# A change to a kernel

A Trainium2 kernel in Tile. Each change is traced through the code before it is run; then its result is given, and at the end why.

## The inputs

From the reference program:

~~~python
D_MODEL = 1024
BATCH = 1
SEQ = 1024
DEPTH = 1
GRID_W = 64
HEAD_DIM = 64
N_Q_HEADS = 8
N_KV_HEADS = 2
GQA_GROUP = N_Q_HEADS // N_KV_HEADS
ATTN_WIDTH = N_Q_HEADS * HEAD_DIM
KV_WIDTH = N_KV_HEADS * HEAD_DIM
Q_BLOCK = 128
AXIAL_DIM = HEAD_DIM // 2
ROPE_THETA = 10000.0
CHUNK = 128
N_GROUPS = 8
GMLP_WIDTH = 512
GROUP_DIM = GMLP_WIDTH // N_GROUPS
N_BRANCHES = 2
EPS = 1e-6
IN_SIZES = (ATTN_WIDTH, KV_WIDTH, KV_WIDTH, ATTN_WIDTH,
            GMLP_WIDTH, GMLP_WIDTH, GMLP_WIDTH, N_BRANCHES * D_MODEL)
IN_WIDTH = sum(IN_SIZES)
IN_SPLITS = tuple(int(s) for s in np.cumsum(IN_SIZES)[:-1])
kernel_name = "hybrid_gqa_axialrope_gmlp_gated_merge"
_drawn_inputs = setup_inputs
def setup_inputs(seed: int = 0) -> dict:
    key = jax.random.key(seed)
    ks = jax.random.split(key, 16)
    L = DEPTH
    nrm = lambda k, shape, fan: jax.random.normal(k, shape, jnp.float32) * (fan ** -0.5)
    return {
        "x": jax.random.normal(ks[0], (BATCH, SEQ, D_MODEL), jnp.float32),
        "norm_gain": 1.0 + 0.05 * jax.random.normal(ks[1], (L, D_MODEL), jnp.float32),
        "w_in": nrm(ks[2], (L, D_MODEL, IN_WIDTH), D_MODEL),
        "q_gain": 1.0 + 0.05 * jax.random.normal(ks[3], (L, HEAD_DIM), jnp.float32),
        "k_gain": 1.0 + 0.05 * jax.random.normal(ks[4], (L, HEAD_DIM), jnp.float32),
        "w_proj_attn": nrm(ks[5], (L, ATTN_WIDTH, D_MODEL), ATTN_WIDTH),
        "ln_v_gain": 1.0 + 0.05 * jax.random.normal(ks[6], (L, GMLP_WIDTH), jnp.float32),
        "ln_v_bias": 0.02 * jax.random.normal(ks[7], (L, GMLP_WIDTH), jnp.float32),
        "w_spatial": nrm(ks[8], (L, N_GROUPS, CHUNK, CHUNK), CHUNK),
        "b_spatial": 1.0 + 0.05 * jax.random.normal(ks[9], (L, N_GROUPS, CHUNK), jnp.float32),
        "w_proj_gmlp": nrm(ks[10], (L, GMLP_WIDTH, D_MODEL), GMLP_WIDTH),
        "b_merge": 0.02 * jax.random.normal(ks[11], (L, N_BRANCHES, D_MODEL), jnp.float32),
        "w_out": nrm(ks[12], (L, D_MODEL, D_MODEL), D_MODEL),
        "final_gain": 1.0 + 0.05 * jax.random.normal(ks[13], (D_MODEL,), jnp.float32),
    }
def setup_inputs(seed=0):
    import zlib
    import numpy as np
    out = dict(_drawn_inputs(seed))
    spreads = {}
    factors = {'q_gain': 8.0,
     'k_gain': 8.0,
     'w_proj_attn': 3.203,
     'ln_v_gain': 5.473,
     'ln_v_bias': 29.435,
     'b_spatial': 5.721,
     'b_merge': 8.0}
    for name, (base, spread) in spreads.items():
        noise = np.random.default_rng([zlib.crc32(name.encode()), seed]).standard_normal(out[name].shape)
        drawn = base * np.exp(spread * noise) if base else spread * noise
        out[name] = __import__('jax').numpy.asarray(drawn.astype(out[name].dtype))
    for name, factor in factors.items():
        out[name] = (out[name] * factor).astype(out[name].dtype)
    return out
~~~

## The kernel

This version passes the check below.

~~~python
import math
from contextlib import ExitStack
import concourse.bass as bass
import concourse.tile as tile
from concourse import mybir
from concourse.masks import make_identity
from concourse._compat import with_exitstack
F32 = mybir.dt.float32
F32R = mybir.dt.float32r
F16 = mybir.dt.float16
AF = mybir.ActivationFunctionType
ALU = mybir.AluOpType
AX = mybir.AxisListType
P = 128
NT = 8
D = 1024
EPS = 1e-6
PSCALE = 32768.0
GELU_C = math.sqrt(2.0 / math.pi)
W_VIN, W_Q, W_KV, W_TR, W_PROJ, W_OUT = 0, 4, 8, 10, 38, 46
C_GAIN, C_BM, C_LNG, C_LNB, C_BSP, C_QG, C_QGS, C_KG, C_KGS, C_COS, C_SIN, C_END = (
    0, 8, 24, 28, 32, 544, 608, 672, 736, 800, 1312, 1824)
@with_exitstack
def hybrid_block_kernel(
    ctx: ExitStack,
    tc: tile.TileContext,
    x: bass.AP,
    xT: bass.AP,
    wall: bass.AP,
    cst: bass.AP,
    fgr: bass.AP,
    wsp: bass.AP,
    out: bass.AP,
):
    nc = tc.nc
    act, dve, pool, pe = nc.scalar, nc.vector, nc.gpsimd, nc.tensor
    sb = ctx.enter_context(tc.tile_pool(name="sb", bufs=1))
    ps = ctx.enter_context(tc.tile_pool(name="ps", bufs=1, space=bass.MemoryType.PSUM))
    BUFS = {"xh": 8, "xl": 8, "T16": 3, "P": 2, "p16": 2, "ptr": 4, "og": 2, "rB": 1}
    def t4(tag, name, dt=F32, shape=(P, 1024)):
        return sb.tile(list(shape), dt, tag=tag, bufs=BUFS[tag], name=name)
    def t2(name, dt=F32):
        return sb.tile([P, 512], dt, tag="t2", bufs=4, name=name)
    def t8(tag, bufs, name, dt=F32R):
        return sb.tile([P, 2, 1024], dt, tag=tag, bufs=bufs, name=name)
    def small(name, n=1):
        return sb.tile([P, n], F32, tag=f"sm{n}", bufs=8 if n == 1 else 3, name=name)
    def const(shape, name, dt=F32):
        return sb.tile(shape, dt, tag=name, bufs=1, name=name)
    def ps_s(name):
        return ps.tile([P, 1024], F32, tag="S", bufs=2, name=name)
    def ps_o(name):
        return ps.tile([P, 512], F32, tag="o", bufs=2, name=name)
    def ps_z(name):
        return ps.tile([P, 512], F32, tag="z", bufs=2, name=name)
    def ps_oz(i, name):
        return (ps_z if i % 2 else ps_o)(name)
    def H(h):
        return slice(512 * h, 512 * h + 512)
    def C(c):
        return slice(128 * c, 128 * c + 128)
    def heads(ap):
        return ap.rearrange("p (h d) -> p h d", d=64)
    mhalf = const([P, 16], "mhalf")
    dve.memset(mhalf, -0.5)
    warm = const([P, 1], "warm")
    act.activation(warm, mhalf[:, 0:1], AF.Exp)
    cs = const([P, C_BSP], "cs")
    gain = cs[:, C_GAIN:C_GAIN + 8]
    ident = const([P, P], "ident")
    make_identity(nc, ident)
    identr = const([P, P], "identr", F32R)
    dve.tensor_copy(identr, ident)
    ones = t2("ones")[:, 0:P]
    dve.memset(ones, 1.0)
    def hi_part(eng, hi, raw):
        if eng is pool:
            pool.tensor_scalar(out=hi, in0=raw, scalar1=1.0, scalar2=1.0, op0=ALU.mult, op1=ALU.mult)
        elif eng is act:
            act.copy(hi, raw)
        else:
            dve.tensor_copy(hi, raw)
    def split(hi, lo, raw, eng):
        hi_part(eng, hi, raw)
        dve.tensor_tensor(out=lo, in0=raw, in1=hi.bitcast(F32), op=ALU.subtract)
    def load_w(i, half):
        raw = sb.tile([P, 512], F32, tag="wraw", bufs=3, name=f"wraw{i}{half}")
        nc.sync.dma_start(out=raw, in_=wall[i, :, H(half)])
        return raw
    def stream_w(i, half):
        raw = load_w(i, half)
        hi = sb.tile([P, 512], F32R, tag="wh", bufs=3, name=f"wh{i}{half}")
        lo = sb.tile([P, 512], F32R, tag="wl", bufs=3, name=f"wl{i}{half}")
        split(hi, lo, raw, pool)
        return hi, lo
    def power_rstd(dst, ssq, n, inv):
        dve.tensor_scalar(out=dst, in0=ssq, scalar1=inv, scalar2=EPS, op0=ALU.mult, op1=ALU.add)
        pool.tensor_tensor(out=dst, in0=dst, in1=mhalf[:, 0:n], op=ALU.pow)
    xh, xl = [], []
    xsq = t4("rB", "xsq")
    def load_x(dt):
        raw = t4("T16", f"xraw{dt}")
        hi = t4("xh", f"xh{dt}", F32R)
        lo = t4("xl", f"xl{dt}", F32R)
        for r in ([H(0), H(1)] if dt == 0 else [slice(0, 1024)]):
            nc.sync.dma_start(out=raw[:, r], in_=xT[C(dt), r])
        if dt == 0:
            nc.scalar.dma_start(out=cs, in_=cst[:, 0:C_BSP])
        for r in ([H(0), H(1)] if dt == 0 else [slice(0, 1024)]):
            act.activation(hi[:, r], raw[:, r], AF.Copy, scale=gain[:, dt:dt + 1])
            dve.scalar_tensor_tensor(out=lo[:, r], in0=raw[:, r], scalar=gain[:, dt:dt + 1], in1=hi[:, r].bitcast(F32),
                                     op0=ALU.mult, op1=ALU.subtract)
        xh.append(hi)
        xl.append(lo)
        return raw
    def add_square(dt, raw):
        if dt == 0:
            act.activation(xsq, raw, AF.Square)
        else:
            sq = t4("og", f"xsq{dt}")
            act.activation(sq, raw, AF.Square)
            pool.tensor_tensor(out=xsq, in0=xsq, in1=sq, op=ALU.add)
    def mm3(o, ah, al, bh, bl, start, stop):
        pe.matmul(o, ah, bh, start=start, stop=False)
        pe.matmul(o, ah, bl, start=False, stop=False)
        pe.matmul(o, al, bh, start=False, stop=stop)
    kvb = [ps_oz(b, f"kv{b}") for b in range(4)]
    for i in range(4):
        for j in range(2):
            dt = 2 * i + j
            raw = load_x(dt)
            if j == 0:
                wh, wl = stream_w(W_KV + i // 2, i % 2)
            r = slice(256 * j, 256 * j + 256)
            for tt in range(NT):
                o = kvb[tt // 2][:, 256 * (tt % 2):256 * (tt % 2) + 256]
                mm3(o, xh[dt][:, C(tt)], xl[dt][:, C(tt)], wh[:, r], wl[:, r],
                    dt == 0 and tt % 2 == 0, dt == 7 and tt % 2 == 1)
            add_square(dt, raw)
    kn = t4("T16", "kn")
    vn = t4("T16", "vn")
    for b in range(4):
        src = kvb[b].rearrange("p (t e) -> p t e", e=256)
        r = slice(256 * b, 256 * b + 256)
        act.copy(kn[:, r].rearrange("p (t e) -> p t e", e=128), src[:, :, 0:128])
        dve.tensor_copy(vn[:, r].rearrange("p (t e) -> p t e", e=128), src[:, :, 128:256])
    def nat_weights(first, dts):
        ws = []
        for dt in dts:
            raw = load_w(first + dt // 2, dt % 2)
            if dt % 2 == 0:
                hi = t4("P" if dt < 4 else "p16", f"nh{first}{dt}", F32R)
                lo = t4("ptr", f"nl{first}{dt}", F32R)
            split(hi[:, H(dt % 2)], lo[:, H(dt % 2)], raw, pool)
            ws.append((hi[:, H(dt % 2)], lo[:, H(dt % 2)]))
        return ws
    def nat_group(name, g, ws):
        sp = ps_s(f"{name}{g}")
        for dt in range(8):
            for k in range(2):
                c = C(2 * g + k)
                mm3(sp[:, H(k)], xh[dt][:, c], xl[dt][:, c], ws[dt][0], ws[dt][1], dt == 0, dt == 7)
        return sp
    wq = nat_weights(W_Q, range(8))
    ssp = ps_z("ssx")
    for tt in range(NT):
        pe.matmul(ssp[:, 2 * tt:2 * tt + 2], xsq[:, C(tt)], ones[:, 0:2], start=True, stop=True)
    rstd = const([P, NT], "rstd")
    power_rstd(rstd, ssp[:, 0:16].rearrange("p (t k) -> p t k", k=2)[:, :, 0], NT, 1.0 / D)
    bmh = const([P, 16], "bmh")
    dve.tensor_scalar(out=bmh, in0=cs[:, C_BM:C_BM + 16], scalar1=0.5, scalar2=None, op0=ALU.mult)
    rstdh = const([P, NT], "rstdh")
    dve.tensor_scalar(out=rstdh, in0=rstd, scalar1=0.5, scalar2=None, op0=ALU.mult)
    rsq = const([P, NT], "rsq")
    dve.tensor_tensor(out=rsq, in0=rstd, in1=rstd, op=ALU.mult)
    tabs = sb.tile([P, 4, 1024], F32, tag="vm", bufs=1, name="tabs")
    nc.sync.dma_start(out=tabs[:, 0, :], in_=cst[:, C_COS:C_END])
    gq = t2("gq")
    nc.sync.dma_start(out=gq[:, 0:256], in_=cst[:, C_QG:C_QG + 256])
    dve.tensor_scalar(out=gq[:, 0:128], in0=gq[:, 0:128], scalar1=0.125, scalar2=None, op0=ALU.mult)
    for n, o in ((2, 128), (1, 0)):
        for half in range(2):
            pool.tensor_tensor(
                out=heads(tabs[:, n, H(half)]), in0=heads(tabs[:, 0, H(half)]),
                in1=gq[:, None, o + 64 * half:o + 64 * half + 64].broadcast_to([P, 8, 64]),
                op=ALU.mult)
    Aq, Bq = (heads(tabs[:, 1, H(i)]) for i in range(2))
    Ak, Bk = (heads(tabs[:, 2, H(i)]) for i in range(2))
    def head_norm(src, tmp, t0, n, name):
        act.activation(tmp, src, AF.Square)
        f = small(name, 16)
        f3 = f.rearrange("p (t h) -> p t h", t=n)
        bc = [P, n, 16 // n]
        dve.tensor_reduce(out=f, in_=heads(tmp), axis=AX.X, op=ALU.add)
        dve.tensor_tensor(out=f3, in0=f3, in1=rsq[:, t0:t0 + n, None].broadcast_to(bc), op=ALU.mult)
        power_rstd(f, f, 16, 1.0 / 64)
        dve.tensor_tensor(out=f3, in0=f3, in1=rstd[:, t0:t0 + n, None].broadcast_to(bc), op=ALU.mult)
        dve.tensor_tensor(out=heads(src), in0=heads(src), in1=f[:, :, None].broadcast_to([P, 16, 64]), op=ALU.mult)
    def rope(src, tmp, A, B, n, nh):
        for k in range(n if nh > 2 else nh):
            def pick(ap, shared):
                v = ap.rearrange("p (t h a b c) -> p t h a b c", t=n, h=nh, a=2, b=2)
                return v[:, k] if nh > 2 else v[:, :, k]
            s5, t5 = pick(src, False), pick(tmp, False)
            b5 = B.rearrange("p t (a b c) -> p t a b c", a=2, b=2)
            b5 = b5[:, k:k + 1] if nh > 2 else b5
            for b in range(2):
                pool.tensor_tensor(out=t5[:, :, :, b, :], in0=s5[:, :, :, 1 - b, :],
                                   in1=b5[:, :, :, b, :].broadcast_to([P, 8, 2, 16]), op=ALU.mult)
        s4 = src.rearrange("p (t h d) -> p t h d", t=n, h=nh)
        dve.tensor_tensor(out=s4, in0=s4, in1=A[:, :, None, :].broadcast_to([P, n, nh, 64]), op=ALU.mult)
        dve.tensor_tensor(out=src, in0=src, in1=tmp, op=ALU.add)
    vS = sb.tile([P, 8, 2, 128], F32R, tag="vS", bufs=1, name="vS")
    kT = sb.tile([P, 4, 1024], F32R, tag="kT", bufs=1, name="kT")
    v3 = vn.rearrange("p (t e) -> p t e", e=128)
    pool.tensor_tensor(out=v3, in0=v3, in1=rstd[:, :, None].broadcast_to([P, 8, 128]), op=ALU.mult)
    v4 = vn.rearrange("p (t h d) -> p t h d", h=2, d=64)
    act.copy(vS[:, :, :, 0:64], v4)
    dve.tensor_tensor(out=vS[:, :, :, 64:128], in0=v4, in1=vS[:, :, :, 0:64].bitcast(F32), op=ALU.subtract)
    ktmp = t4("T16", "ktmp")
    head_norm(kn, ktmp, 0, 8, "kf")
    rope(kn, ktmp, Ak, Bk, 8, 2)
    kr4 = kn.rearrange("p (t v d) -> p t v d", v=2, d=64)
    for tt in range(NT):
        kd = t2(f"kd{tt}", F32R).rearrange("p (v s e d) -> p v s e d", v=2, s=2, e=2)
        pt = ps_oz(tt, f"ktp{tt}").bitcast(F32R)
        for v in range(2):
            src = kr4[:, tt, v, None, :].broadcast_to([P, 2, 64])
            act.copy(kd[:, v, 0], src)
            dve.tensor_tensor(out=kd[:, v, 1], in0=src, in1=kd[:, v, 0].bitcast(F32), op=ALU.subtract)
            for s in range(2):
                pe.transpose(pt[:, C(2 * v + s)], kd[:, v, s].rearrange("p e d -> p (e d)"), identr)
        act.copy(kT[:, :, C(tt)], pt.bitcast(F32).rearrange("p (s k) -> p s k", k=128))
    rB = t4("rB", "rB")
    for hh in range(2):
        dg = t2(f"dg{hh}")
        for k in range(4):
            tt = 4 * hh + k
            dve.tensor_scalar(out=dg[:, C(k)], in0=ident, scalar1=rstdh[:, tt:tt + 1], scalar2=None, op0=ALU.mult)
        pt = ps_oz(hh, f"rb{hh}")
        pe.matmul(pt, ones, dg, start=True, stop=True)
        act.copy(rB[:, H(hh)], pt)
    qT = [t8("qT", 4, f"qT{j}") for j in range(4)]
    def q_post(g, qst):
        tmp = t4("T16", f"qtmp{g}")
        head_norm(qst, tmp, 2 * g, 2, f"qf{g}")
        rope(qst, tmp, Aq[:, 2 * g:2 * g + 2], Bq[:, 2 * g:2 * g + 2], 2, 8)
        q4 = qst.rearrange("p (t h d) -> p t h d", h=8, d=64)
        for k in range(2):
            tt = 2 * g + k
            for hh in range(2):
                qs = t2(f"qs{tt}{hh}", F32R).rearrange("p (h d) -> p h d", d=128)
                src = q4[:, k, 4 * hh:4 * hh + 4, :]
                act.copy(qs[:, :, 0:64], src)
                dve.tensor_tensor(out=qs[:, :, 64:128], in0=src, in1=qs[:, :, 0:64].bitcast(F32), op=ALU.subtract)
                pt = ps_oz(hh, f"qtp{tt}{hh}").bitcast(F32R)
                for h in range(4):
                    pe.transpose(pt[:, C(h)], qs[:, h, :], identr)
                for i in range(2):
                    act.copy(qT[2 * hh + i][:, :, C(tt)],
                             pt[:, 256 * i:256 * i + 256].bitcast(F32).rearrange("p (h t) -> p h t", t=128))
    qsts = {}
    for g in range(4):
        sp = nat_group("q", g, wq)
        qsts[g] = t4("og", f"qst{g}")
        act.copy(qsts[g], sp)
        if g:
            q_post(g - 1, qsts[g - 1])
    wv = nat_weights(W_VIN, range(8))
    wsh = t4("og", "wsh", F32R)
    wsl = t4("og", "wsl", F32R)
    wsr = []
    for h in range(2):
        raw = sb.tile([P, 512], F32, tag="wraw", bufs=3, name=f"wspr{h}")
        wsr.append(raw)
        nc.sync.dma_start(out=raw, in_=wsp[:, H(h)])
        split(wsh[:, H(h)], wsl[:, H(h)], raw, pool)
    bsp = t2("bsp")
    nc.sync.dma_start(out=bsp, in_=cst[:, C_BSP:C_BSP + 512])
    bterm = const([P, 4, 128], "bterm")
    for h in range(2):
        pt = ps_oz(h, f"wsum{h}")
        pe.matmul(pt, ones, wsr[h], start=True, stop=True)
        for t in (2 * h, 2 * h + 1):
            for g2 in range(2):
                rows = slice(64 * g2, 64 * g2 + 64)
                dve.scalar_tensor_tensor(
                    out=bterm[rows, t, :], in0=pt[rows, C(2 * (t % 2) + g2)], scalar=cs[rows, C_LNB + t:C_LNB + t + 1],
                    in1=bsp[rows, C(t)], op0=ALU.mult, op1=ALU.add)
    def gelu_of_half(w, t):
        act.activation(t, w, AF.Square, scale=2.0)
        pool.tensor_scalar(out=t, in0=t, scalar1=0.044715, scalar2=1.0, op0=ALU.mult, op1=ALU.add)
        pool.tensor_tensor(out=t, in0=t, in1=w, op=ALU.mult)
        act.activation(t, t, AF.Tanh, scale=2.0 * GELU_C)
        dve.scalar_tensor_tensor(out=t, in0=t, scalar=1.0, in1=w, op0=ALU.add, op1=ALU.mult)
    def v_post(c, w):
        g = t2(f"vg{c}")
        gelu_of_half(w, g)
        st = small(f"st{c}", 6)
        dve.bn_stats(st, g)
        mv = small(f"mv{c}", 2)
        dve.bn_aggr(mv, st)
        rs = small(f"rs{c}")
        power_rstd(rs, mv[:, 1:2], 1, 1.0)
        dve.tensor_scalar(out=g, in0=g, scalar1=mv[:, 0:1], scalar2=rs, op0=ALU.subtract, op1=ALU.mult)
        vhl = t4("T16", f"vv{c}", F32R)
        split(vhl[:, 0:512], vhl[:, 512:1024], g, act)
        return vhl
    def spatial(c, vhl):
        vh, vl = vhl[:, 0:512], vhl[:, 512:1024]
        for hp in range(2):
            pt = ps_oz(hp, f"sp{c}{hp}")
            for k in range(2):
                t = 2 * hp + k
                r = slice(256 * t, 256 * t + 256)
                mm3(pt[:, 256 * k:256 * k + 256], vh[:, C(t)], vl[:, C(t)], wsh[:, r], wsl[:, r], True, True)
            p3 = pt.rearrange("p (k i) -> p k i", k=2)
            for g2 in range(2):
                rows = slice(64 * g2, 64 * g2 + 64)
                act.copy(vm[rows, 2 * hp:2 * hp + 2, C(c)], p3[rows, :, C(g2)])
    for g in range(4):
        sp = nat_group("v", g, wv)
        st = t4("T16", f"vst{g}")
        for k in range(2):
            c = 2 * g + k
            act.activation(st[:, H(k)], sp[:, H(k)], AF.Copy, scale=rstdh[:, c:c + 1])
        if g == 0:
            q_post(3, qsts[3])
            vm = sb.tile([P, 4, 1024], F32, tag="vm", bufs=1, name="vm")
        for k in range(2):
            c = 2 * g + k
            spatial(c, v_post(c, st[:, H(k)]))
    for t in range(4):
        m3 = vm[:, t, :].rearrange("p (c i) -> p c i", i=128)
        dve.scalar_tensor_tensor(out=m3, in0=m3, scalar=cs[:, C_LNG + t:C_LNG + t + 1],
                                 in1=bterm[:, t:t + 1, :].broadcast_to([P, 8, 128]), op0=ALU.mult, op1=ALU.add)
    def z_mm(o, ws, h):
        for dt in range(8):
            wh, wl = ws[dt // 4]
            pe.matmul(o, wh[:, C(dt % 4)], xh[dt][:, H(h)], start=(dt == 0), stop=False)
            pe.matmul(o, wh[:, C(dt % 4)], xl[dt][:, H(h)], start=False, stop=False)
            pe.matmul(o, wl[:, C(dt % 4)], xh[dt][:, H(h)], start=False, stop=(dt == 7))
    def silu2(zp, h, name):
        w = t2(f"{name}w")
        dve.tensor_tensor(out=w, in0=zp, in1=rB[:, H(h)], op=ALU.mult)
        t = t2(f"{name}t")
        act.activation(t, w, AF.Tanh)
        dve.scalar_tensor_tensor(out=t, in0=t, scalar=1.0, in1=w, op0=ALU.add, op1=ALU.mult)
        return t
    def fill_u(et, h, ws):
        zp = ps_z(f"u{et}{h}")
        z_mm(zp, ws, h)
        w = t2(f"uw{et}{h}")
        dve.tensor_tensor(out=w, in0=zp, in1=rB[:, H(h)], op=ALU.mult)
        t = t2(f"ut{et}{h}")
        gelu_of_half(w, t)
        pool.tensor_tensor(out=vm[:, et, H(h)], in0=vm[:, et, H(h)], in1=t, op=ALU.mult)
    def fill_b(et, h, ws):
        zp = ps_z(f"gb{et}{h}")
        z_mm(zp, ws, h)
        t = silu2(zp, h, f"gb{et}{h}")
        pool.tensor_tensor(out=vm[:, et, H(h)], in0=vm[:, et, H(h)], in1=t, op=ALU.mult)
    og, gat = {}, {}
    def fill_a(et, h, ws):
        zp = ps_z(f"ga{et}{h}")
        z_mm(zp, ws, h)
        t = silu2(zp, h, f"ga{et}{h}")
        pool.tensor_tensor(out=t, in0=t, in1=og[et][:, H(h)], op=ALU.mult)
        if h == 0:
            gat[et] = t8("qT", 4, f"gat{et}")
        split(gat[et][:, 0, H(h)], gat[et][:, 1, H(h)], t, act)
    T16 = {}
    def scores(j, qt, h):
        sp = ps_s(f"s{j}{qt}{h}")
        v = j // 2
        qs = qT[j][:, h, C(qt)]
        for hf in range(2):
            pe.matmul(sp[:, H(hf)], qs, kT[:, 2 * v, H(hf)], start=True, stop=False)
            pe.matmul(sp[:, H(hf)], qs, kT[:, 2 * v + 1, H(hf)], start=False, stop=True)
        nm = small(f"nm{j}{qt}{h}")
        dve.tensor_reduce(out=nm, in_=sp, axis=AX.X, op=ALU.max, negate=True)
        Pt = t4("P", f"P{j}{qt}{h}")
        rsum = small(f"rsum{j}{qt}{h}")
        act.activation(Pt, sp, AF.Exp, bias=nm, accum_out=rsum)
        ri = small(f"ri{j}{qt}{h}")
        dve.tensor_scalar(out=ri, in0=rsum, scalar1=1.0 / PSCALE, scalar2=None, op0=ALU.mult)
        dve.reciprocal(ri, ri)
        p16 = t4("p16", f"p16{j}{qt}{h}", F16, (P, 2048))
        pool.tensor_scalar(out=p16[:, 0:1024], in0=Pt, scalar1=ri, scalar2=1.0, op0=ALU.mult, op1=ALU.mult)
        dve.scalar_tensor_tensor(out=p16[:, 1024:2048], in0=Pt, scalar=ri, in1=p16[:, 0:1024],
                                 op0=ALU.mult, op1=ALU.subtract)
        T = t4("T16", f"T{j}{qt}{h}", F16, (P, 16, 128))
        nc.sync.dma_start_transpose(T, p16)
        T16[j, qt, h] = T
    def mix(j, qt):
        v = j // 2
        ot = ps_o(f"o{j}{qt}")
        for a in range(2):
            ph = t4("ptr", f"ph{j}{qt}{a}", F32R).rearrange("p (k h q) -> p k h q", h=2, q=128)
            pl = t4("ptr", f"pl{j}{qt}{a}", F32R).rearrange("p (k h q) -> p k h q", h=2, q=128)
            for h in range(2):
                T = T16[j, qt, h]
                act.copy(ph[:, :, h, :], T[:, 4 * a:4 * a + 4, :])
                pool.tensor_scalar(out=pl[:, :, h, :], in0=T[:, 8 + 4 * a:12 + 4 * a, :], scalar1=1.0, scalar2=1.0,
                                   op0=ALU.mult, op1=ALU.mult)
            for k in range(4):
                kt = 4 * a + k
                for p, last in ((ph, False), (pl, kt == 7)):
                    pe.matmul(ot[:, 0:256], vS[:, kt, v, :], p[:, k].rearrange("p h q -> p (h q)"),
                              start=(kt == 0 and p is ph), stop=last)
        o2 = t2(f"o2{j}{qt}")[0:64, 0:256]
        act.activation(o2, ot[64:128, 0:256], AF.Copy, scale=1.0 / PSCALE)
        if qt == 0:
            og[j] = t4("og", f"og{j}")
        for h in range(2):
            dve.scalar_tensor_tensor(out=og[j][64 * h:64 * h + 64, C(qt)], in0=ot[0:64, C(h)], scalar=1.0 / PSCALE,
                                     in1=o2[:, C(h)], op0=ALU.mult, op1=ALU.add)
    order = ["u0", "b0", "u1", "a0", "b1", "u2", "a1", "b2", "u3", "a2", "b3", "a3"]
    halves = [(o[0], int(o[1]), h) for o in order for h in range(2)]
    ramp = 2
    steps = len(halves) - ramp
    plan = {}
    for i, f in enumerate(halves[ramp:]):
        plan.setdefault(31 if i == steps - 1 else i * 32 // steps, []).append(f)
    hs = [(j, qt, h) for j in range(4) for qt in range(NT) for h in range(2)]
    ws = {}
    base = {"a": 0, "u": 4, "b": 8}
    fill = {"a": fill_a, "u": fill_u, "b": fill_b}
    def run_fill(k, et, h):
        if h == 0:
            ws[k, et] = [stream_w(W_TR + base[k] + et, i) for i in range(2)]
        fill[k](et, h, ws[k, et])
    ahead = 4
    for n in range(ahead):
        scores(*hs[n])
    for f in halves[:ramp]:
        run_fill(*f)
    for n in range(32):
        for m in (2 * n + ahead, 2 * n + ahead + 1):
            if m < 64:
                scores(*hs[m])
        mix(*hs[2 * n][:2])
        for f in plan.get(n, []):
            run_fill(*f)
    gmh = sb.tile([P, 4, 1024], F32R, tag="kT", bufs=1, name="gmh")
    gml = []
    for et in range(4):
        lo = t4("ptr", f"gml{et}", F32R)
        split(gmh[:, et, :], lo, vm[:, et, :], pool)
        gml.append(lo)
    y_hi = sb.tile([P, 4, 1024], F32, tag="vm", bufs=1, name="y47")
    ys = []
    for dt in range(8):
        gates = []
        for b in range(2):
            ws = [stream_w(W_TR + 12 + 8 * b + dt, i) for i in range(2)]
            zp = ps_s(f"g{b}{dt}")
            t = t4("T16", f"gg{b}{dt}")
            for h in range(2):
                z_mm(zp[:, H(h)], ws, h)
                dve.tensor_tensor(out=t[:, H(h)], in0=zp[:, H(h)], in1=rB[:, H(h)], op=ALU.mult)
            act.activation(t, t, AF.Tanh, bias=bmh[:, 8 * b + dt:8 * b + dt + 1])
            gates.append(t)
        y = t4(("P", "p16")[dt // 2], f"y{dt}") if dt < 4 else y_hi[:, dt - 4, :]
        for b in range(2):
            wh, wl = stream_w(W_PROJ + dt, b)
            yp = ps_s(f"y{b}{dt}")
            for h in range(2):
                for et in range(4):
                    if b == 0:
                        gh, gl = gat[et][:, 0, H(h)], gat[et][:, 1, H(h)]
                    else:
                        gh, gl = gmh[:, et, H(h)], gml[et][:, H(h)]
                    c = C(et)
                    pe.matmul(yp[:, H(h)], wh[:, c], gh, start=(et == 0), stop=False)
                    pe.matmul(yp[:, H(h)], wh[:, c], gl, start=False, stop=False)
                    pe.matmul(yp[:, H(h)], wl[:, c], gh, start=False, stop=(et == 3))
            dst = gates[1] if b else y
            for h in range(2):
                dve.scalar_tensor_tensor(out=dst[:, H(h)], in0=gates[b][:, H(h)], scalar=1.0, in1=yp[:, H(h)],
                                         op0=ALU.add, op1=ALU.mult)
        pool.tensor_tensor(out=y, in0=y, in1=gates[1], op=ALU.add)
        ys.append(y)
    yh, yl = [], []
    for dt in range(8):
        hi = t4("xh", f"yh{dt}", F32R)
        lo = t4("xl", f"yl{dt}", F32R)
        split(hi, lo, ys[dt], act)
        yh.append(hi)
        yl.append(lo)
    fg = t4("rB", "fg")
    nc.sync.dma_start(out=fg, in_=fgr)
    wo = []
    def load_wo(dt):
        if dt == 0:
            t = t8("vS", 1, "wo0")
            hl = t[:, 0, :], t[:, 1, :]
        elif dt == 1:
            hl = t4("og", "wo1h", F32R), t4("og", "wo1l", F32R)
        elif dt < 6:
            t = t8("qT", 4, f"wo{dt}")
            hl = t[:, 0, :], t[:, 1, :]
        else:
            if dt == 6:
                load_wo.t = sb.tile([P, 4, 1024], F32R, tag="kT", bufs=1, name="wo67")
            hl = load_wo.t[:, 2 * dt - 12, :], load_wo.t[:, 2 * dt - 11, :]
        for h in range(2):
            split(hl[0][:, H(h)], hl[1][:, H(h)], load_w(W_OUT + dt, h), pool)
        wo.append(hl)
    def out_mm(o, dt, tt, h):
        mm3(o, yh[dt][:, C(tt)], yl[dt][:, C(tt)], wo[dt][0][:, H(h)], wo[dt][1][:, H(h)], dt == 0, dt == 7)
    x_hi = [None]
    def finish(tt, halves):
        if tt < 4:
            xn = t4(("P", "p16")[tt // 2], f"xr{tt}")
        else:
            if tt == 4:
                x_hi[0] = sb.tile([P, 4, 1024], F32, tag="vm", bufs=1, name="xr47")
            xn = x_hi[0][:, tt - 4, :]
        nc.sync.dma_start(out=xn, in_=x[C(tt), :])
        for h in range(2):
            dve.scalar_tensor_tensor(out=xn[:, H(h)], in0=halves[h], scalar=0.5, in1=xn[:, H(h)],
                                     op0=ALU.mult, op1=ALU.add)
        sq = t4("T16", f"sq{tt}")
        ss = small(f"ss{tt}")
        act.activation(sq, xn, AF.Square, accum_out=ss)
        power_rstd(ss, ss, 1, 1.0 / D)
        dve.scalar_tensor_tensor(out=xn, in0=xn, scalar=ss, in1=fg, op0=ALU.mult, op1=ALU.mult)
        nc.sync.dma_start(out=out[C(tt), :], in_=xn)
    sps = [ps_s(f"wos{i}") for i in range(2)]
    banks = [s[:, H(h)] for s in sps for h in range(2)] + [ps_oz(i, f"wo{i}") for i in range(4)]
    for dt in range(8):
        load_wo(dt)
        for tt in range(4):
            for h in range(2):
                out_mm(banks[2 * tt + h], dt, tt, h)
    for tt in range(4):
        finish(tt, [banks[2 * tt], banks[2 * tt + 1]])
    for tt in range(4, 8):
        sp = ps_s(f"wo{tt}")
        for h in range(2):
            for dt in range(8):
                out_mm(sp[:, H(h)], dt, tt, h)
        finish(tt, [sp[:, H(0)], sp[:, H(1)]])
def _layout(a):
    import numpy as np
    f = np.float32
    x = a["x"][0]
    w = a["w_in"][0]
    def nat(cols, per):
        m = w[:, cols].reshape(8 // per, per, 128, -1).transpose(0, 2, 1, 3)
        return m.reshape(8 // per, 128, 1024)
    tr = np.concatenate([w[:, 768:1792], w[:, 2304:4864]], axis=1)
    tr = tr.reshape(8, 128, 28, 128).transpose(2, 1, 0, 3).reshape(28, 128, 1024)
    pj = np.stack([a["w_proj_attn"][0], a["w_proj_gmlp"][0]])
    pj = pj.reshape(2, 4, 128, 8, 128).transpose(3, 2, 0, 1, 4).reshape(8, 128, 1024)
    wall = np.concatenate([nat(slice(1792, 2304), 2), nat(slice(0, 512), 2), nat(slice(512, 768), 4),
                           tr, pj, a["w_out"][0].reshape(8, 128, 1024)])
    t = np.arange(1024)
    inv = f(10000.0) ** (-np.arange(0, 32, 2, dtype=f) / f(32))
    ra = (t // 64).astype(f)[:, None] * inv
    ca = (t % 64).astype(f)[:, None] * inv
    cos = np.concatenate([np.cos(ra), np.cos(ra), np.cos(ca), np.cos(ca)], axis=1)
    sin = np.concatenate([-np.sin(ra), np.sin(ra), -np.sin(ca), np.sin(ca)], axis=1)
    cos, sin = (m.astype(f).reshape(8, 128, 64).transpose(1, 0, 2).reshape(128, 512) for m in (cos, sin))
    def swap(g):
        return g.reshape(2, 2, 16)[:, ::-1].reshape(64)
    def rep(v):
        return np.broadcast_to(v, (128,) + v.shape).reshape(128, -1)
    qg, kg = a["q_gain"][0], a["k_gain"][0]
    bs = np.repeat(a["b_spatial"][0].reshape(4, 2, 128), 64, axis=1).transpose(1, 0, 2).reshape(128, 512)
    cst = np.concatenate([
        a["norm_gain"][0].reshape(8, 128).T, a["b_merge"][0].reshape(16, 128).T,
        a["ln_v_gain"][0].reshape(4, 128).T, a["ln_v_bias"][0].reshape(4, 128).T, bs,
        rep(qg), rep(swap(qg)), rep(kg), rep(swap(kg)), cos, sin], axis=1)
    wsp = a["w_spatial"][0].transpose(2, 0, 1).reshape(128, 1024)
    arrays = [x, x.T, wall, cst, rep(a["final_gain"]), wsp]
    return [np.ascontiguousarray(v) for v in arrays]
_NAMES = ["x", "xT", "wall", "cst", "fgr", "wsp"]
def kernel(**inputs):
    import numpy as _np
    import concourse.bacc as _bacc
    import concourse.tile as _tile
    from concourse import mybir as _mybir
    from concourse.bass_utils import run_bass_kernel_spmd as _run
    ins = {k: _np.asarray(v) for k, v in inputs.items()}
    nc = _bacc.Bacc("TRN2", target_bir_lowering=False, num_devices=1, dynamic_dma_scratch_size=1024)
    arrays, args = {}, []
    for name, a in zip(_NAMES, _layout(ins)):
        arrays[f"in_{name}_dram"] = a
        args.append(nc.dram_tensor(f"in_{name}_dram", a.shape, _mybir.dt.from_np(a.dtype), kind="ExternalInput").ap())
    args.append(nc.dram_tensor("out_0_dram", (1024, 1024), _mybir.dt.float32, kind="ExternalOutput").ap())
    with _tile.TileContext(nc, schedule_with_timeline_sim=True) as tc:
        hybrid_block_kernel(tc, *args)
    r = _run(nc, [arrays], core_ids=[0])
    return r.results[0]["out_0_dram"].reshape(1, 1024, 1024)
~~~

## The check

Each version is built for the chip and then run in the instruction-level simulator with its race detector on. The run must end, and the outputs must be finite and agree with the reference within bounds. A version can fail by a data race, a semaphore race, a deadlock, NaN or inf, wrong values, a read of memory that it has not written, or a refusal by the build. The simulator fills memory that was never written with NaN and refuses most reads of bytes that still belong to an earlier tile. Tile gives a tile its slot at its first write; tiles of one tag take their slots in the order in which the code first writes them, while other ready work may be reordered; a deadlock over slots is found when the kernel is built.

## Change 1, to the kernel above

~~~diff
--- before.py
+++ after.py
@@ -67,7 +67,7 @@
     act.activation(warm, mhalf[:, 0:1], AF.Exp)
     cs = const([P, C_BSP], "cs")
     gain = cs[:, C_GAIN:C_GAIN + 8]
-    ident = const([P, P], "ident")
+    ident = t2("ident")[:, 0:P]
     make_identity(nc, ident)
     identr = const([P, P], "identr", F32R)
     dve.tensor_copy(identr, ident)
@@ -80,18 +80,18 @@
             act.copy(hi, raw)
         else:
             dve.tensor_copy(hi, raw)
-    def split(hi, lo, raw, eng):
+    def split(hi, lo, raw, eng, eng_lo=dve):
         hi_part(eng, hi, raw)
-        dve.tensor_tensor(out=lo, in0=raw, in1=hi.bitcast(F32), op=ALU.subtract)
+        eng_lo.tensor_tensor(out=lo, in0=raw, in1=hi.bitcast(F32), op=ALU.subtract)
     def load_w(i, half):
         raw = sb.tile([P, 512], F32, tag="wraw", bufs=3, name=f"wraw{i}{half}")
         nc.sync.dma_start(out=raw, in_=wall[i, :, H(half)])
         return raw
-    def stream_w(i, half):
+    def stream_w(i, half, eng=pool, eng_lo=dve):
         raw = load_w(i, half)
         hi = sb.tile([P, 512], F32R, tag="wh", bufs=3, name=f"wh{i}{half}")
         lo = sb.tile([P, 512], F32R, tag="wl", bufs=3, name=f"wl{i}{half}")
-        split(hi, lo, raw, pool)
+        split(hi, lo, raw, eng, eng_lo)
         return hi, lo
     def power_rstd(dst, ssq, n, inv):
         dve.tensor_scalar(out=dst, in0=ssq, scalar1=inv, scalar2=EPS, op0=ALU.mult, op1=ALU.add)
@@ -138,7 +138,7 @@
                     dt == 0 and tt % 2 == 0, dt == 7 and tt % 2 == 1)
             add_square(dt, raw)
     kn = t4("T16", "kn")
-    vn = t4("T16", "vn")
+    vn = t4("og", "vn")
     for b in range(4):
         src = kvb[b].rearrange("p (t e) -> p t e", e=256)
         r = slice(256 * b, 256 * b + 256)
@@ -161,7 +161,7 @@
                 c = C(2 * g + k)
                 mm3(sp[:, H(k)], xh[dt][:, c], xl[dt][:, c], ws[dt][0], ws[dt][1], dt == 0, dt == 7)
         return sp
-    wq = nat_weights(W_Q, range(8))
+    wv = nat_weights(W_VIN, range(8))
     ssp = ps_z("ssx")
     for tt in range(NT):
         pe.matmul(ssp[:, 2 * tt:2 * tt + 2], xsq[:, C(tt)], ones[:, 0:2], start=True, stop=True)
@@ -173,19 +173,67 @@
     dve.tensor_scalar(out=rstdh, in0=rstd, scalar1=0.5, scalar2=None, op0=ALU.mult)
     rsq = const([P, NT], "rsq")
     dve.tensor_tensor(out=rsq, in0=rstd, in1=rstd, op=ALU.mult)
-    tabs = sb.tile([P, 4, 1024], F32, tag="vm", bufs=1, name="tabs")
-    nc.sync.dma_start(out=tabs[:, 0, :], in_=cst[:, C_COS:C_END])
-    gq = t2("gq")
-    nc.sync.dma_start(out=gq[:, 0:256], in_=cst[:, C_QG:C_QG + 256])
-    dve.tensor_scalar(out=gq[:, 0:128], in0=gq[:, 0:128], scalar1=0.125, scalar2=None, op0=ALU.mult)
-    for n, o in ((2, 128), (1, 0)):
-        for half in range(2):
-            pool.tensor_tensor(
-                out=heads(tabs[:, n, H(half)]), in0=heads(tabs[:, 0, H(half)]),
-                in1=gq[:, None, o + 64 * half:o + 64 * half + 64].broadcast_to([P, 8, 64]),
-                op=ALU.mult)
-    Aq, Bq = (heads(tabs[:, 1, H(i)]) for i in range(2))
-    Ak, Bk = (heads(tabs[:, 2, H(i)]) for i in range(2))
+    wsh = t4("og", "wsh", F32R)
+    wsl = t4("og", "wsl", F32R)
+    wsr = []
+    for h in range(2):
+        raw = sb.tile([P, 512], F32, tag="wraw", bufs=3, name=f"wspr{h}")
+        wsr.append(raw)
+        nc.sync.dma_start(out=raw, in_=wsp[:, H(h)])
+        split(wsh[:, H(h)], wsl[:, H(h)], raw, pool)
+    bsp = t2("bsp")
+    nc.sync.dma_start(out=bsp, in_=cst[:, C_BSP:C_BSP + 512])
+    bterm = const([P, 4, 128], "bterm")
+    for h in range(2):
+        pt = ps_o(f"wsum{h}")
+        pe.matmul(pt, ones, wsr[h], start=True, stop=True)
+        for t in (2 * h, 2 * h + 1):
+            for g2 in range(2):
+                rows = slice(64 * g2, 64 * g2 + 64)
+                dve.scalar_tensor_tensor(
+                    out=bterm[rows, t, :], in0=pt[rows, C(2 * (t % 2) + g2)], scalar=cs[rows, C_LNB + t:C_LNB + t + 1],
+                    in1=bsp[rows, C(t)], op0=ALU.mult, op1=ALU.add)
+    rB = t4("rB", "rB")
+    for hh in range(2):
+        dg = t2(f"dg{hh}")
+        for k in range(4):
+            tt = 4 * hh + k
+            dve.tensor_scalar(out=dg[:, C(k)], in0=identr.bitcast(F32), scalar1=rstdh[:, tt:tt + 1], scalar2=None, op0=ALU.mult)
+        pt = ps_oz(hh, f"rb{hh}")
+        pe.matmul(pt, ones, dg, start=True, stop=True)
+        act.copy(rB[:, H(hh)], pt)
+    def gelu_of_half(w, t):
+        act.activation(t, w, AF.Square, scale=2.0)
+        pool.tensor_scalar(out=t, in0=t, scalar1=0.044715, scalar2=1.0, op0=ALU.mult, op1=ALU.add)
+        pool.tensor_tensor(out=t, in0=t, in1=w, op=ALU.mult)
+        act.activation(t, t, AF.Tanh, scale=2.0 * GELU_C)
+        dve.scalar_tensor_tensor(out=t, in0=t, scalar=1.0, in1=w, op0=ALU.add, op1=ALU.mult)
+    def v_post(c, w):
+        g = t2(f"vg{c}")
+        gelu_of_half(w, g)
+        st = small(f"st{c}", 6)
+        dve.bn_stats(st, g)
+        mv = small(f"mv{c}", 2)
+        dve.bn_aggr(mv, st)
+        rs = small(f"rs{c}")
+        power_rstd(rs, mv[:, 1:2], 1, 1.0)
+        dve.tensor_scalar(out=g, in0=g, scalar1=mv[:, 0:1], scalar2=rs, op0=ALU.subtract, op1=ALU.mult)
+        vh = sb.tile([P, 512], F32R, tag="wh", bufs=3, name=f"vh{c}")
+        vl = sb.tile([P, 512], F32R, tag="wl", bufs=3, name=f"vl{c}")
+        split(vh, vl, g, act)
+        return vh, vl
+    def spatial(c, vhl):
+        vh, vl = vhl
+        for hp in range(2):
+            pt = ps_oz(hp, f"sp{c}{hp}")
+            for k in range(2):
+                t = 2 * hp + k
+                r = slice(256 * t, 256 * t + 256)
+                mm3(pt[:, 256 * k:256 * k + 256], vh[:, C(t)], vl[:, C(t)], wsh[:, r], wsl[:, r], True, True)
+            p3 = pt.rearrange("p (k i) -> p k i", k=2)
+            for g2 in range(2):
+                rows = slice(64 * g2, 64 * g2 + 64)
+                act.copy(vm[rows, 2 * hp:2 * hp + 2, C(c)], p3[rows, :, C(g2)])
     def head_norm(src, tmp, t0, n, name):
         act.activation(tmp, src, AF.Square)
         f = small(name, 16)
@@ -210,6 +258,55 @@
         s4 = src.rearrange("p (t h d) -> p t h d", t=n, h=nh)
         dve.tensor_tensor(out=s4, in0=s4, in1=A[:, :, None, :].broadcast_to([P, n, nh, 64]), op=ALU.mult)
         dve.tensor_tensor(out=src, in0=src, in1=tmp, op=ALU.add)
+    def q_post(g, qst):
+        tmp = t4("og", f"qtmp{g}")
+        head_norm(qst, tmp, 2 * g, 2, f"qf{g}")
+        rope(qst, tmp, Aq[:, 2 * g:2 * g + 2], Bq[:, 2 * g:2 * g + 2], 2, 8)
+        q4 = qst.rearrange("p (t h d) -> p t h d", h=8, d=64)
+        for k in range(2):
+            tt = 2 * g + k
+            qs = t4("ptr", f"qs{tt}", F32R).rearrange("p (h d) -> p h d", d=128)
+            act.copy(qs[:, :, 0:64], q4[:, k])
+            dve.tensor_tensor(out=qs[:, :, 64:128], in0=q4[:, k], in1=qs[:, :, 0:64].bitcast(F32), op=ALU.subtract)
+            for hh in range(2):
+                pt = ps_o(f"qtp{tt}{hh}").bitcast(F32R)
+                for h in range(4):
+                    pe.transpose(pt[:, C(h)], qs[:, 4 * hh + h, :], identr)
+                for i in range(2):
+                    act.copy(qT[2 * hh + i][:, :, C(tt)],
+                             pt[:, 256 * i:256 * i + 256].bitcast(F32).rearrange("p (h t) -> p h t", t=128))
+    vm = sb.tile([P, 4, 1024], F32, tag="vm", bufs=1, name="vm")
+    vst = {}
+    def v_group(g):
+        sp = nat_group("v", g, wv)
+        for k in range(2):
+            c = 2 * g + k
+            if c % 4 == 0:
+                vst["t"] = t8("qT", 4, f"vst{c}", F32)
+            vst[c] = vst["t"][:, c % 4 // 2, H(c % 2)]
+            act.activation(vst[c], sp[:, H(k)], AF.Copy, scale=rstdh[:, c:c + 1])
+    def v_finish(g):
+        for c in (2 * g, 2 * g + 1):
+            spatial(c, v_post(c, vst[c]))
+    v_group(0)
+    v_group(1)
+    v_finish(0)
+    ktmp = t4("T16", "ktmp")
+    rtk = t8("qT", 4, "rtk", F32)
+    tq = t4("T16", "tabq")
+    tabq = [tq[:, H(i)] for i in range(2)]
+    nc.sync.dma_start(out=rtk[:, 0, :], in_=cst[:, C_COS:C_END])
+    gq = t2("gq")
+    nc.sync.dma_start(out=gq[:, 0:256], in_=cst[:, C_QG:C_QG + 256])
+    dve.tensor_scalar(out=gq[:, 0:128], in0=gq[:, 0:128], scalar1=0.125, scalar2=None, op0=ALU.mult)
+    for tab, o in (((rtk[:, 1, H(0)], rtk[:, 1, H(1)]), 128), (tabq, 0)):
+        for half in range(2):
+            pool.tensor_tensor(
+                out=heads(tab[half]), in0=heads(rtk[:, 0, H(half)]),
+                in1=gq[:, None, o + 64 * half:o + 64 * half + 64].broadcast_to([P, 8, 64]),
+                op=ALU.mult)
+    Aq, Bq = (heads(t) for t in tabq)
+    Ak, Bk = (heads(rtk[:, 1, H(i)]) for i in range(2))
     vS = sb.tile([P, 8, 2, 128], F32R, tag="vS", bufs=1, name="vS")
     kT = sb.tile([P, 4, 1024], F32R, tag="kT", bufs=1, name="kT")
     v3 = vn.rearrange("p (t e) -> p t e", e=128)
@@ -217,7 +314,6 @@
     v4 = vn.rearrange("p (t h d) -> p t h d", h=2, d=64)
     act.copy(vS[:, :, :, 0:64], v4)
     dve.tensor_tensor(out=vS[:, :, :, 64:128], in0=v4, in1=vS[:, :, :, 0:64].bitcast(F32), op=ALU.subtract)
-    ktmp = t4("T16", "ktmp")
     head_norm(kn, ktmp, 0, 8, "kf")
     rope(kn, ktmp, Ak, Bk, 8, 2)
     kr4 = kn.rearrange("p (t v d) -> p t v d", v=2, d=64)
@@ -231,109 +327,29 @@
             for s in range(2):
                 pe.transpose(pt[:, C(2 * v + s)], kd[:, v, s].rearrange("p e d -> p (e d)"), identr)
         act.copy(kT[:, :, C(tt)], pt.bitcast(F32).rearrange("p (s k) -> p s k", k=128))
-    rB = t4("rB", "rB")
-    for hh in range(2):
-        dg = t2(f"dg{hh}")
-        for k in range(4):
-            tt = 4 * hh + k
-            dve.tensor_scalar(out=dg[:, C(k)], in0=ident, scalar1=rstdh[:, tt:tt + 1], scalar2=None, op0=ALU.mult)
-        pt = ps_oz(hh, f"rb{hh}")
-        pe.matmul(pt, ones, dg, start=True, stop=True)
-        act.copy(rB[:, H(hh)], pt)
-    qT = [t8("qT", 4, f"qT{j}") for j in range(4)]
-    def q_post(g, qst):
-        tmp = t4("T16", f"qtmp{g}")
-        head_norm(qst, tmp, 2 * g, 2, f"qf{g}")
-        rope(qst, tmp, Aq[:, 2 * g:2 * g + 2], Bq[:, 2 * g:2 * g + 2], 2, 8)
-        q4 = qst.rearrange("p (t h d) -> p t h d", h=8, d=64)
-        for k in range(2):
-            tt = 2 * g + k
-            for hh in range(2):
-                qs = t2(f"qs{tt}{hh}", F32R).rearrange("p (h d) -> p h d", d=128)
-                src = q4[:, k, 4 * hh:4 * hh + 4, :]
-                act.copy(qs[:, :, 0:64], src)
-                dve.tensor_tensor(out=qs[:, :, 64:128], in0=src, in1=qs[:, :, 0:64].bitcast(F32), op=ALU.subtract)
-                pt = ps_oz(hh, f"qtp{tt}{hh}").bitcast(F32R)
-                for h in range(4):
-                    pe.transpose(pt[:, C(h)], qs[:, h, :], identr)
-                for i in range(2):
-                    act.copy(qT[2 * hh + i][:, :, C(tt)],
-                             pt[:, 256 * i:256 * i + 256].bitcast(F32).rearrange("p (h t) -> p h t", t=128))
+    v_group(2)
+    v_finish(1)
+    v_group(3)
+    v_finish(2)
+    wq = nat_weights(W_Q, range(8))
     qsts = {}
+    qT = None
     for g in range(4):
         sp = nat_group("q", g, wq)
-        qsts[g] = t4("og", f"qst{g}")
+        if g == 0:
+            v_finish(3)
+            for t in range(4):
+                m3 = vm[:, t, :].rearrange("p (c i) -> p c i", i=128)
+                dve.scalar_tensor_tensor(out=m3, in0=m3, scalar=cs[:, C_LNG + t:C_LNG + t + 1],
+                                         in1=bterm[:, t:t + 1, :].broadcast_to([P, 8, 128]),
+                                         op0=ALU.mult, op1=ALU.add)
+        qsts[g] = t4("T16", f"qst{g}")
         act.copy(qsts[g], sp)
+        if g == 1:
+            qT = [t8("qT", 4, f"qT{j}") for j in range(4)]
         if g:
             q_post(g - 1, qsts[g - 1])
-    wv = nat_weights(W_VIN, range(8))
-    wsh = t4("og", "wsh", F32R)
-    wsl = t4("og", "wsl", F32R)
-    wsr = []
-    for h in range(2):
-        raw = sb.tile([P, 512], F32, tag="wraw", bufs=3, name=f"wspr{h}")
-        wsr.append(raw)
-        nc.sync.dma_start(out=raw, in_=wsp[:, H(h)])
-        split(wsh[:, H(h)], wsl[:, H(h)], raw, pool)
-    bsp = t2("bsp")
-    nc.sync.dma_start(out=bsp, in_=cst[:, C_BSP:C_BSP + 512])
-    bterm = const([P, 4, 128], "bterm")
-    for h in range(2):
-        pt = ps_oz(h, f"wsum{h}")
-        pe.matmul(pt, ones, wsr[h], start=True, stop=True)
-        for t in (2 * h, 2 * h + 1):
-            for g2 in range(2):
-                rows = slice(64 * g2, 64 * g2 + 64)
-                dve.scalar_tensor_tensor(
-                    out=bterm[rows, t, :], in0=pt[rows, C(2 * (t % 2) + g2)], scalar=cs[rows, C_LNB + t:C_LNB + t + 1],
-                    in1=bsp[rows, C(t)], op0=ALU.mult, op1=ALU.add)
-    def gelu_of_half(w, t):
-        act.activation(t, w, AF.Square, scale=2.0)
-        pool.tensor_scalar(out=t, in0=t, scalar1=0.044715, scalar2=1.0, op0=ALU.mult, op1=ALU.add)
-        pool.tensor_tensor(out=t, in0=t, in1=w, op=ALU.mult)
-        act.activation(t, t, AF.Tanh, scale=2.0 * GELU_C)
-        dve.scalar_tensor_tensor(out=t, in0=t, scalar=1.0, in1=w, op0=ALU.add, op1=ALU.mult)
-    def v_post(c, w):
-        g = t2(f"vg{c}")
-        gelu_of_half(w, g)
-        st = small(f"st{c}", 6)
-        dve.bn_stats(st, g)
-        mv = small(f"mv{c}", 2)
-        dve.bn_aggr(mv, st)
-        rs = small(f"rs{c}")
-        power_rstd(rs, mv[:, 1:2], 1, 1.0)
-        dve.tensor_scalar(out=g, in0=g, scalar1=mv[:, 0:1], scalar2=rs, op0=ALU.subtract, op1=ALU.mult)
-        vhl = t4("T16", f"vv{c}", F32R)
-        split(vhl[:, 0:512], vhl[:, 512:1024], g, act)
-        return vhl
-    def spatial(c, vhl):
-        vh, vl = vhl[:, 0:512], vhl[:, 512:1024]
-        for hp in range(2):
-            pt = ps_oz(hp, f"sp{c}{hp}")
-            for k in range(2):
-                t = 2 * hp + k
-                r = slice(256 * t, 256 * t + 256)
-                mm3(pt[:, 256 * k:256 * k + 256], vh[:, C(t)], vl[:, C(t)], wsh[:, r], wsl[:, r], True, True)
-            p3 = pt.rearrange("p (k i) -> p k i", k=2)
-            for g2 in range(2):
-                rows = slice(64 * g2, 64 * g2 + 64)
-                act.copy(vm[rows, 2 * hp:2 * hp + 2, C(c)], p3[rows, :, C(g2)])
-    for g in range(4):
-        sp = nat_group("v", g, wv)
-        st = t4("T16", f"vst{g}")
-        for k in range(2):
-            c = 2 * g + k
-            act.activation(st[:, H(k)], sp[:, H(k)], AF.Copy, scale=rstdh[:, c:c + 1])
-        if g == 0:
-            q_post(3, qsts[3])
-            vm = sb.tile([P, 4, 1024], F32, tag="vm", bufs=1, name="vm")
-        for k in range(2):
-            c = 2 * g + k
-            spatial(c, v_post(c, st[:, H(k)]))
-    for t in range(4):
-        m3 = vm[:, t, :].rearrange("p (c i) -> p c i", i=128)
-        dve.scalar_tensor_tensor(out=m3, in0=m3, scalar=cs[:, C_LNG + t:C_LNG + t + 1],
-                                 in1=bterm[:, t:t + 1, :].broadcast_to([P, 8, 128]), op0=ALU.mult, op1=ALU.add)
+    q_post(3, qsts[3])
     def z_mm(o, ws, h):
         for dt in range(8):
             wh, wl = ws[dt // 4]
@@ -370,6 +386,8 @@
             gat[et] = t8("qT", 4, f"gat{et}")
         split(gat[et][:, 0, H(h)], gat[et][:, 1, H(h)], t, act)
     T16 = {}
+    WENG = (act, pool)
+    PLENG = (pool, pool, act, act)
     def scores(j, qt, h):
         sp = ps_s(f"s{j}{qt}{h}")
         v = j // 2
@@ -401,14 +419,13 @@
             for h in range(2):
                 T = T16[j, qt, h]
                 act.copy(ph[:, :, h, :], T[:, 4 * a:4 * a + 4, :])
-                pool.tensor_scalar(out=pl[:, :, h, :], in0=T[:, 8 + 4 * a:12 + 4 * a, :], scalar1=1.0, scalar2=1.0,
-                                   op0=ALU.mult, op1=ALU.mult)
+                hi_part(PLENG[2 * a + h], pl[:, :, h, :], T[:, 8 + 4 * a:12 + 4 * a, :])
             for k in range(4):
                 kt = 4 * a + k
                 for p, last in ((ph, False), (pl, kt == 7)):
                     pe.matmul(ot[:, 0:256], vS[:, kt, v, :], p[:, k].rearrange("p h q -> p (h q)"),
                               start=(kt == 0 and p is ph), stop=last)
-        o2 = t2(f"o2{j}{qt}")[0:64, 0:256]
+        o2 = sb.tile([64, 256], F32, tag="o2", bufs=1, name=f"o2{j}{qt}")
         act.activation(o2, ot[64:128, 0:256], AF.Copy, scale=1.0 / PSCALE)
         if qt == 0:
             og[j] = t4("og", f"og{j}")
@@ -417,7 +434,7 @@
                                      in1=o2[:, C(h)], op0=ALU.mult, op1=ALU.add)
     order = ["u0", "b0", "u1", "a0", "b1", "u2", "a1", "b2", "u3", "a2", "b3", "a3"]
     halves = [(o[0], int(o[1]), h) for o in order for h in range(2)]
-    ramp = 2
+    ramp = 3
     steps = len(halves) - ramp
     plan = {}
     for i, f in enumerate(halves[ramp:]):
@@ -428,7 +445,7 @@
     fill = {"a": fill_a, "u": fill_u, "b": fill_b}
     def run_fill(k, et, h):
         if h == 0:
-            ws[k, et] = [stream_w(W_TR + base[k] + et, i) for i in range(2)]
+            ws[k, et] = [stream_w(W_TR + base[k] + et, i, *WENG) for i in range(2)]
         fill[k](et, h, ws[k, et])
     ahead = 4
     for n in range(ahead):
~~~

### Trace

**Step 1. Hunks.**
- `ident` leaves its constant slot for tag `t2`. `split` and `stream_w` gain engine arguments.
- `vn` moves from `T16` to `og`.
- `wv` is loaded before `wq`. `wsh`, `wsl`, `bterm`, `rB`, the gelu and spatial helpers move up. The diagonal reads `identr.bitcast(F32)`, and `vh`/`vl` use `wh`/`wl`.
- `q_post` takes `qtmp` from `og`, `qs` from `ptr` and `qtp` from bank tag `o`. `vst` and `rtk` use tag `qT`. `tabq` and `qst` use `T16`.
- `qT` is created at g == 1. The v groups now stand before the q groups, with `v_finish(3)` at g == 0.
- `WENG` and `PLENG` choose copy engines. `o2` gets its own tag, [64, 256], bufs=1.
- `ramp` goes from 2 to 3, which alters `steps` and `plan`.

**Step 2. Is there space?** The total is near the limit, so bytes per partition are added.
- Tags of 4 KiB tiles: xh 32, xl 32, T16 12, P 8, p16 8, ptr 16, og 8, rB 4, together 120 KiB.
- t2 8, qT 32, vS 8, kT 16, vm 16, wraw 6, wh 6, wl 6 bring it to 218 KiB = 223232.
- Small tiles, padded to 32 bytes: mhalf 64, warm 32, cs 128, ident 512, identr 512, rstd 32, bmh 64, rstdh 32, rsq 32, bterm 2048, sm1 256, sm16 192, sm6 96, sm2 96, together 4096.

The earlier version needs 227328. This one drops 512 for `ident` and adds 1024 for `o2`: 227840. The Trainium skill gives 224 KiB active per partition on its SBUF page, 229376 bytes; less the 1024 of `dynamic_dma_scratch_size=1024` that is 228352. It fits by 512 bytes, if nothing else is reserved.

**Step 3. `ident` in `t2`.** Its bytes are written by `make_identity` and read by `dve.tensor_copy(identr, ident)` only. The later diagonal reads `identr`, whose 0 and 1 values survive the F32R copy. Order in `t2`: ident, ones, bsp, dg0, dg1. `dg1` can take the freed ident slot. The body of `make_identity` is not printed; a [128, 128] view is what it receives.

**Step 4. `og` has two slots, but vn, wsh and wsl are three tiles: a cycle?** `wsl` waits for `vn` to be released. The last readers of `vn` are `act.copy(vS[:, :, :, 0:64], v4)` and the subtract beside it. They stand later in the code, after `v_finish(0)`, but need only `rstd` and the fresh slot of `vS`. Neither depends on `wsl`, so this ready work can be placed earlier. `qtmp0` then waits for `wsh` or `wsl`, whose last readers are the matmuls of `v_finish(3)`, issued at g == 0. No cycle.

**Step 5. `ptr` has four slots, all held by the lows of `wq` when `qs0` wants one.** `qs0` needs a release after the matmuls of `nat_group("q", 3, wq)`. Do those need `q_post(0)`? Their `S` slots: q0 in 0, q1 in 1, q2 in 0 after the copy to `qsts[0]`, q3 in 1 after the copy to `qsts[1]`. In `T16`, tabq holds one slot, and qst0 and qst1 take those of kn and ktmp. Only qst2 waits for `q_post(0)`, and q3's matmuls do not need qst2. They may run ahead on TensorE, the lows are released, and `qs0` starts.

**Step 6. Tag `qT`.** First writes: vst0, rtk, vst4, qT0 to qT3. For c = 0, 1, 2, 3 the index `c % 4 // 2` is 0, 0, 1, 1 and the half 0, 1, 0, 1, so all of vst0 is written. qT0 takes the fourth slot. The others wait for `v_finish(1)`, the k rope and `v_finish(3)`, all earlier in code. `rtk[:, 0]` arrives by DMA and `rtk[:, 1]` by the table loop before `rope` reads `Ak`, `Bk`; `tabq` is filled by the same loop with offset 0.

**Step 7. vm, vh, engines.** `spatial` writes column c of `vm` for c = 0 to 7 before the `m3` loop reads it. `vh` and `vl` rotate through three slots and are freed by the `mm3` of `spatial`. `hi_part(act, ...)` is an ScalarE copy from SBUF F16 to SBUF F32R, legal in both memories. `o2` is now written whole, as [64, 256], before its reads.

**Step 8. Does the new `ramp` keep `plan` behind the attention output?** `halves` lists u0 at 0, 1; b0 at 2, 3; u1 at 4, 5; a0 at 6, 7. `fill_a` reads `og[et][:, H(h)]`. `og[0][:, C(qt)]` is written by `mix(0, qt)` at n = qt. So a0 half 0 needs n ≥ 3, and a0 half 1 (columns 512 to 1023, qt 4 to 7) needs n ≥ 7.

Before: steps = 22; a0 half 1 had i = 5, 160 // 22 = 7, just after `mix(0, 7)`.

Now: steps = 24 − 3 = 21.
- a0 half 0: i = 3, 96 // 21 = 4. Safe.
- a0 half 1: i = 4, 128 // 21 = 6. The loop at n = 6 runs `mix(0, 6)` and then `fill_a(0, 1, ...)`. Columns 896 to 1023 of `og[0]` are to be written by `mix(0, 7)` at n = 7.

So `pool.tensor_tensor(out=t, in0=t, in1=og[et][:, H(h)], op=ALU.mult)` is traced before their only writer. Dependencies follow the traced accesses: the read waits for qt 4, 5, 6, and the qt 7 write becomes a later write that must wait for this read. No schedule lets it come first.

**Step 9. What do those bytes hold?** The slot of `og[0]` belonged to an earlier `qtmp` tile. The new tile has not written these 128 columns, so the read meets bytes that still belong to the earlier tile, which the simulator refuses.

**Step 10. Remaining gates.** a1: i = 9, 10 give 13 and 15, needs 11 and 15. a2: i = 15, 16 give 22 and 24, needs 19 and 23. a3: i = 19 gives 28, needs 27; the last is pinned to 31. Only a0 half 1 is early. With three `wh` slots, b0 takes the free one and one released by u0's second half, so that ramp order closes.

**Step 11. Weighing.** The slot cycles of steps 4 and 5 dissolve through independent ready work. The space margin is thin but positive. The read in step 8 is certain on every schedule, and it comes before any output exists to compare. The forecast is a refusal over bytes of `og[0]` that its tile never wrote.

Verdict before the run: it reads memory that it has not written, or goes out of bounds (chance of passing: 4 in 100).

### Result

The version read memory that it had not written, or went out of bounds.

~~~text
RuntimeError: Attempt to read data for sbuf tensor og0_1803 (id: 252) accessed memory that's potentially conflicting with
  - qtmp2_1443 (line 41, id: 185)
~~~

## Trying a fix

Steps 8 and 9 found it: `og0_1803` (id 252) is `og[0]`, and `qtmp2_1443` (id 185, line 41) is the earlier `og` tile in its bytes. With `ramp = 3`, flooring puts a0 half 1 at n = 6; rounding up gives 7.

~~~diff
--- before.py
+++ after.py
@@ -439,5 +439,5 @@
     plan = {}
     for i, f in enumerate(halves[ramp:]):
-        plan.setdefault(31 if i == steps - 1 else i * 32 // steps, []).append(f)
+        plan.setdefault(31 if i == steps - 1 else (i * 32 + steps - 1) // steps, []).append(f)
     hs = [(j, qt, h) for j in range(4) for qt in range(NT) for h in range(2)]
     ws = {}
~~~

Rounded up, the a fills fall at n = 5 and 7, 14 and 16, 23 and 25, 29 and 31; they need 3 and 7, 11 and 15, 19 and 23, 27 and 31. Each `gat` also follows the last `scores` on its `qT` tile, at n = 5, 13, 21, 29. The three ramp fills and all space totals stay. A second fault hidden behind the refusal, or a new slot cycle, is the remaining risk, and looks small. Chance of passing: 90 in 100.

The patched version passed the check.

The run confirms that the gated read now follows its writer; the patched version was not run on a chip. The patch cures the fault and keeps `ramp = 3`. It also moves fills that were never early, such as u1's first half from n = 1 to 2. The order still rests on count, with no stated tie to `mix`. Setting `ramp` back to 2 would also mend it, but takes back that line.

## Why change 1 failed

The deciding rule is Tile's: in traced order a column must be written before the fill that reads it, since dependencies follow the traced order and cannot call in a write that is traced later. Before the change the spacing by count met that rule only by the value of `steps`; no line stated it. A chip would be harmed too (not run): by the traced order the multiply takes stale values into `gat[0]`, which feeds the output.

The trace in hindsight. The forecast was right, and step 8 decided it. Step 9's "an earlier `qtmp` tile" is borne out by the message, and step 10's gates recount correctly.

Step 2's sum holds, but its limit rested on a guess ("if nothing else is reserved"). Step 3 rested on the unprinted body of `make_identity`. The patched version was built and passed, which settles the doubts of steps 2 to 5. The runs showed no second fault behind the first.

To carry over. When a change alters a count that spaces work, recompute the trip of every item that reads a tile filled piece by piece, and compare it with the trip that writes the last piece that the item reads.
